# A change to a kernel

A Trainium2 kernel in Tile for eight cores. Each change is traced through the code before it is run; then its result is given, and at the end why.

## The reference

~~~python
import math
import jax, jax.numpy as jnp
from jax import lax
import numpy as np
D_MODEL = 1024
BATCH = 1
SEQ = 2048
DEPTH = 1
HEAD_DIM = 64
CONV_WIDTH = D_MODEL // 2
CONV_GROUPS = CONV_WIDTH // HEAD_DIM
CONV_K = 3
LRU_WIDTH = D_MODEL
LRU_HEADS = LRU_WIDTH // HEAD_DIM
LRU_CONV_K = 4
LRU_C = 8.0
MIX_WIDTH = CONV_WIDTH + LRU_WIDTH
IN_COLS = 3 * CONV_WIDTH + 2 * LRU_WIDTH
D_FF = 4 * D_MODEL
EPS = 1e-6
kernel_name = "hymba_style_shortconv_rglru_block"
def rmsnorm(x, g):
    xf = x.astype(jnp.float32)
    y = xf * lax.rsqrt(jnp.mean(xf * xf, axis=-1, keepdims=True) + EPS)
    return (y * g.astype(jnp.float32)).astype(x.dtype)
def causal_dwconv(x, w):
    k_len = w.shape[0]
    s = x.shape[1]
    xp = jnp.pad(x, ((0, 0), (k_len - 1, 0), (0, 0)))
    y = w[0] * xp[:, 0:s]
    for k in range(1, k_len):
        y = y + w[k] * xp[:, k:k + s]
    return y
def block_diag_linear(x, w, b):
    bt, s, _ = x.shape
    xh = x.reshape(bt, s, LRU_HEADS, HEAD_DIM)
    y = jnp.einsum('bshi,hij->bshj', xh, w).reshape(bt, s, LRU_WIDTH)
    return y + b
def rg_lru(x, w_a, b_a, w_x, b_x, lam):
    r = jax.nn.sigmoid(block_diag_linear(x, w_a, b_a).astype(jnp.float32))
    i = jax.nn.sigmoid(block_diag_linear(x, w_x, b_x).astype(jnp.float32))
    log_a = -LRU_C * r * jax.nn.softplus(-lam.astype(jnp.float32))
    a = jnp.exp(log_a)
    mult = jnp.sqrt(-jnp.expm1(2.0 * log_a))
    bx = mult * (i * x.astype(jnp.float32))
    def combine(lhs, rhs):
        a1, b1 = lhs
        a2, b2 = rhs
        return a1 * a2, a2 * b1 + b2
    _, h = lax.associative_scan(combine, (a, bx), axis=1)
    return h.astype(x.dtype)
def setup_float32(seed: int = 0) -> dict:
    key = jax.random.key(0)
    ks = jax.random.split(key, 20)
    L = DEPTH
    nrm = jax.random.normal
    x = nrm(ks[0], (BATCH, SEQ, D_MODEL), jnp.float32)
    norm_mix_g = 1.0 + 0.02 * nrm(ks[1], (L, D_MODEL), jnp.float32)
    w_in = nrm(ks[2], (L, D_MODEL, IN_COLS), jnp.float32) * D_MODEL ** -0.5
    conv_w = nrm(ks[3], (L, CONV_K, CONV_WIDTH), jnp.float32) * CONV_K ** -0.5
    rnn_conv_w = nrm(ks[4], (L, LRU_CONV_K, LRU_WIDTH), jnp.float32) * LRU_CONV_K ** -0.5
    rnn_conv_b = 0.01 * nrm(ks[5], (L, LRU_WIDTH), jnp.float32)
    w_a = nrm(ks[6], (L, LRU_HEADS, HEAD_DIM, HEAD_DIM), jnp.float32) * HEAD_DIM ** -0.5
    b_a = 0.01 * nrm(ks[7], (L, LRU_WIDTH), jnp.float32)
    w_x = nrm(ks[8], (L, LRU_HEADS, HEAD_DIM, HEAD_DIM), jnp.float32) * HEAD_DIM ** -0.5
    b_x = 0.01 * nrm(ks[9], (L, LRU_WIDTH), jnp.float32)
    a_c = jax.random.uniform(ks[10], (L, LRU_WIDTH), jnp.float32, 0.9, 0.999)
    s = a_c ** (1.0 / LRU_C)
    lru_lambda = jnp.log(s) - jnp.log1p(-s)
    g_norm_conv = 1.0 + 0.02 * nrm(ks[11], (L, CONV_WIDTH), jnp.float32)
    g_norm_rnn = 1.0 + 0.02 * nrm(ks[12], (L, LRU_WIDTH), jnp.float32)
    w_out = nrm(ks[13], (L, MIX_WIDTH, D_MODEL), jnp.float32) * MIX_WIDTH ** -0.5
    norm_mlp_g = 1.0 + 0.02 * nrm(ks[14], (L, D_MODEL), jnp.float32)
    w_mlp_in = nrm(ks[15], (L, D_MODEL, D_FF), jnp.float32) * D_MODEL ** -0.5
    w_mlp_out = nrm(ks[16], (L, D_FF, D_MODEL), jnp.float32) * D_FF ** -0.5
    final_norm_g = 1.0 + 0.02 * nrm(ks[17], (D_MODEL,), jnp.float32)
    return {"x": x, "norm_mix_g": norm_mix_g, "w_in": w_in, "conv_w": conv_w,
            "rnn_conv_w": rnn_conv_w, "rnn_conv_b": rnn_conv_b,
            "w_a": w_a, "b_a": b_a, "w_x": w_x, "b_x": b_x,
            "lru_lambda": lru_lambda, "g_norm_conv": g_norm_conv,
            "g_norm_rnn": g_norm_rnn, "w_out": w_out, "norm_mlp_g": norm_mlp_g,
            "w_mlp_in": w_mlp_in, "w_mlp_out": w_mlp_out,
            "final_norm_g": final_norm_g}
def reference_float32(x, norm_mix_g, w_in, conv_w, rnn_conv_w, rnn_conv_b, w_a, b_a,
              w_x, b_x, lru_lambda, g_norm_conv, g_norm_rnn, w_out,
              norm_mlp_g, w_mlp_in, w_mlp_out, final_norm_g):
    split_pts = [CONV_WIDTH, 2 * CONV_WIDTH, 3 * CONV_WIDTH,
                 3 * CONV_WIDTH + LRU_WIDTH]
    for l in range(DEPTH):
        h = rmsnorm(x, norm_mix_g[l])
        u = jnp.einsum('bsd,dc->bsc', h, w_in[l])
        gate_b, gate_c, v, x_r, g = jnp.split(u, split_pts, axis=-1)
        y_conv = gate_b * causal_dwconv(gate_c * v, conv_w[l])
        xr = causal_dwconv(x_r, rnn_conv_w[l]) + rnn_conv_b[l]
        y_rnn = rg_lru(xr, w_a[l], b_a[l], w_x[l], b_x[l], lru_lambda[l])
        y_rnn = y_rnn * jax.nn.gelu(g)
        y = jnp.concatenate([rmsnorm(y_conv, g_norm_conv[l]),
                             rmsnorm(y_rnn, g_norm_rnn[l])], axis=-1)
        x = x + jnp.einsum('bsc,cd->bsd', y, w_out[l])
        h = rmsnorm(x, norm_mlp_g[l])
        z = jnp.square(jax.nn.relu(jnp.einsum('bsd,df->bsf', h, w_mlp_in[l])))
        x = x + jnp.einsum('bsf,fd->bsd', z, w_mlp_out[l])
    return rmsnorm(x, final_norm_g)
_drawn_inputs = setup_float32
def setup_float32(seed=0):
    import zlib
    import numpy as np
    out = dict(_drawn_inputs(seed))
    spreads = {}
    factors = {'b_a': 28.086,
     'b_x': 21.869,
     'g_norm_conv': 82.129,
     'g_norm_rnn': 62.939,
     'norm_mlp_g': 13.776,
     'final_norm_g': 23.358}
    for name, (base, spread) in spreads.items():
        noise = np.random.default_rng([zlib.crc32(name.encode()), seed]).standard_normal(out[name].shape)
        drawn = base * np.exp(spread * noise) if base else spread * noise
        out[name] = __import__('jax').numpy.asarray(drawn.astype(out[name].dtype))
    for name, factor in factors.items():
        out[name] = (out[name] * factor).astype(out[name].dtype)
    return out
def setup_inputs():
    return {k: jnp.asarray(v).astype(jnp.bfloat16) for k, v in setup_float32(0).items()}
def reference(**inputs):
    out = reference_float32(**{k: v.astype(jnp.float32) for k, v in inputs.items()})
    return jax.tree.map(lambda v: v.astype(jnp.bfloat16), out)
~~~

## The kernel

This version passes the check below.

~~~python
from contextlib import ExitStack
import numpy as np
from concourse import bass, mybir
from concourse.libnrt import (
    PhysicalAddress,
    get_dma_mask_from_physical,
    logical_to_physical_core_id,
)
from concourse.masks import make_identity
F32 = mybir.dt.float32
F32R = mybir.dt.float32r
BF16 = mybir.dt.bfloat16
ACT = mybir.ActivationFunctionType
ALU = mybir.AluOpType
AX = mybir.AxisListType
ENG = mybir.EngineType
D = 1024
T = 256
H = 4
EPS = 1e-6
ALL = [list(range(8))]
LNEXP = "natural_log_exp_and_others"
def input_shard_spec():
    return {}
def _core_table():
    t = np.zeros((8, 128, 65), np.float32)
    for core in range(8):
        t[core, :, 64] = float(core > 0)
        for c in range(core):
            for i in range(8):
                t[core, c * 8 + i, i * 8 + 8 - core + c] = 1.0
    return t
def _send_plan(arm):
    rank = arm.logical % 8
    first = arm.logical - rank
    phys = [logical_to_physical_core_id(first + r, arm.node_id_4 & 1, trn_type="TRN2") for r in range(8)]
    assert phys[rank] % 128 == arm.pa.phys % 128
    masks = [get_dma_mask_from_physical(p, phys[0]) for p in phys]
    return rank, phys[0], [[e for e in range(16) if m >> e & 1] for m in masks]
def kernel(tc, ins, outs):
    nc = tc.nc
    x = ins["x"][0]
    out = outs[0][0]
    w_in = ins["w_in"][0].rearrange("(k p) c -> p k c", p=128)
    w_out = ins["w_out"][0].rearrange("(k p) c -> p k c", p=128)
    w_m1 = ins["w_mlp_in"][0].rearrange("(k p) c -> p k c", p=128)
    w_m2 = ins["w_mlp_out"][0].rearrange("(k p) c -> p k c", p=128)
    table = nc.inline_tensor(_core_table(), name="core_table")
    with (
        tc.sbuf_pool(name="wts", bufs=20) as wpool,
        tc.sbuf_pool(name="const", bufs=1) as cpool,
        tc.sbuf_pool(name="work", bufs=2) as pool,
        tc.psum_pool(name="ps", bufs=8) as pp,
        tc.manual_schedule(engines={ENG.PE, ENG.Activation, ENG.DVE}),
    ):
        def bank(name):
            return pp.tile([128, 512], F32, tag="ps", name=name)
        nc.scalar.preload_act_table_set(LNEXP)
        pid = nc.sync.partition_id()
        big = cpool.tile([128, 32, T], BF16, tag="big", name="big")
        bx, gg, yg, ycn, yc = big[:, 0:8, :], big[:, 8:16, :], big[:, 16:24, :], big[:, 24:28, :], big[:, 28:32, :]
        warm = big[:, 28:30, :].rearrange("p a t -> p (a t)")
        nc.vector.memset(warm, 0.0)
        prms = [cpool.tile([128, 128], BF16, name=f"prm{i}") for i in range(4)]
        for t in prms:
            nc.vector.memset(t[:], 0.0)
        xh = pool.tile([H, D], BF16, tag="o1", bufs=1, name="xh")
        xhs = cpool.tile([128, D // 32], BF16, name="xhs")
        xt = cpool.tile([128, 2, D], BF16, name="xt")
        for b in range(2):
            nc.sync.dma_start(out=xt[:, b, :], in_=x[bass.ds(pid * T + b * 128, 128), :])
        row = {}
        def load_prm(eng, key, ap, g, r):
            n = ap.shape[0] * ap.shape[1] // 128
            eng.dma_start(out=prms[g][r:r + n, :], in_=ap.rearrange("a (k p) -> (a k) p", p=128))
            row[key] = g * 128 + r
            return r + n
        apid = nc.scalar.partition_id()
        halo = x[bass.ds((apid * T + 2048 - H) % 2048, H), :]
        nc.scalar.dma_start(out=xh[:, :], in_=halo)
        nc.scalar.dma_start(out=xhs[:, :], in_=halo.rearrange("h (s f) -> (h s) f", f=D // 32))
        identf = cpool.tile([128, 128], F32, name="identf")
        make_identity(nc, identf[:])
        load_prm(nc.gpsimd, "g_mix", ins["norm_mix_g"], 0, 0)
        bd = {}
        wi = {}
        def load_in(c, hh):
            w = wpool.tile([128, 8, 256], BF16, tag="w", name=f"wi{c}{hh}")
            nc.sync.dma_start(out=w[:], in_=w_in[:, :, c * 512 + hh * 256:c * 512 + (hh + 1) * 256])
            return w
        wi[3, 0] = wpool.tile([128, 8, 256], BF16, tag="w", name="wi30")
        for k in (0, 4):
            nc.sync.dma_start(out=wi[3, 0][:, k:k + 4, :], in_=w_in[:, k:k + 4, 1536:1792])
        for key in ("w_a", "w_x"):
            bd[key] = cpool.tile([128, 8, 128], BF16, name="bd_" + key)
        r = 0
        for g, group in enumerate(((("rw", ins["rnn_conv_w"][0]), ("lam", ins["lru_lambda"]), ("rb", ins["rnn_conv_b"])),
                                   (("b_a", ins["b_a"]), ("b_x", ins["b_x"]), ("cw", ins["conv_w"][0])),
                                   (("g_nc", ins["g_norm_conv"]), ("g_nr", ins["g_norm_rnn"]), ("g_mlp", ins["norm_mlp_g"])))):
            r = 0
            for key, ap in group:
                r = load_prm(nc.gpsimd, key, ap, g + 1, r)
        for key in ("w_a", "w_x"):
            nc.vector.memset(bd[key][:], 0.0)
        def load_bd(key):
            src = ins[key][0].rearrange("(j two) i o -> two i j o", two=2)
            nc.sync.dma_start(out=bd[key][0:64, :, 0:64], in_=src[0])
            nc.sync.dma_start(out=bd[key][64:128, :, 64:128], in_=src[1])
        ctab = cpool.tile([128, 65], F32, name="ctab")
        nc.sync.dma_start(out=ctab[:, :], in_=table[bass.ds(pid, 1), :, :].rearrange("o p c -> (o p) c"))
        wi[1, 0] = load_in(1, 0)
        load_bd("w_a")
        load_bd("w_x")
        wi[3, 1] = load_in(3, 1)
        for c, hh in ((2, 0), (4, 0), (0, 0), (4, 1), (1, 1), (2, 1), (0, 1), (5, 0), (5, 1), (6, 0), (6, 1)):
            wi[c, hh] = load_in(c, hh)
        def load_rows(src, i, name):
            w = wpool.tile([128, 2, 1024], BF16, tag="w", name=name)
            nc.sync.dma_start(out=w[:], in_=src[:, 2 * i:2 * i + 2, :])
            return w
        wo = [load_rows(w_out, i, f"wo{i}") for i in range(6)]
        gfin = {}
        for parts, n in ((1, D), (2, 512), (4, 256)):
            gfin[parts] = cpool.tile([128, n], BF16, name=f"gfin{parts}")
            src = ins["final_norm_g"].rearrange("(h d) -> h d", h=parts)
            m = 128 // parts
            for h in range(parts):
                nc.sync.dma_start(out=gfin[parts][h * m:(h + 1) * m, :], in_=src[h:h + 1, :].broadcast_to([m, n]))
        held = {}
        w1 = []
        def load_w1(lo, hi):
            for i in range(lo, hi):
                w = wpool.tile([128, 8, 256], BF16, tag="w", name=f"w1_{i}")
                ld = nc.sync.dma_start(out=w[:], in_=w_m1[:, :, i * 256:(i + 1) * 256])
                if i == lo and lo:
                    tc.add_manual_dep(ld.ins, held["hin"].ins.name,
                                      mybir.DependencyInfo(mybir.DependencyClass.Sync, mybir.DependencyReason.DATA))
                w1.append(w)
        load_w1(0, 2)
        wps = bank("warm")
        def warm_up(n):
            for _ in range(n):
                nc.tensor.matmul(wps[:], lhsT=warm[:, 0:128], rhs=warm, start=True, stop=True)
        warm_up(8)
        ident = cpool.tile([128, 128], BF16, name="ident")
        nc.vector.tensor_copy(ident[:], identf[:])
        ones = cpool.tile([128, 128], BF16, name="ones")
        nc.vector.memset(ones[:], 1.0)
        epsc = cpool.tile([128, 1], F32, name="epsc")
        nc.vector.memset(epsc[:], EPS)
        ss = cpool.tile([128, 6], F32, name="ss")
        nc.vector.memset(ss[:], 0.0)
        onesf = cpool.tile([128, 128], F32R, name="onesf")
        nc.vector.tensor_copy(onesf[:], ones[:])
        segs = cpool.tile([128, H], F32, name="segs")
        nc.vector.tensor_reduce(segs[:], identf[:].rearrange("a (h s) -> a h s", h=H), axis=AX.X, op=ALU.add)
        pps = pp.tile([128, 4, 128], BF16, tag="ps", name="pps")
        par = cpool.tile([128, 4, 128], F32, name="par")
        def to_cols(g, copy=nc.vector.tensor_copy):
            nc.tensor.transpose(pps[:, g, :], prms[g][:], ident[:])
            copy(par[:, g, 0:(8, 48, 28, 20)[g]], pps[:, g, 0:(8, 48, 28, 20)[g]])
        def col(key, j):
            return cols(key, j, 1)
        def cols(key, j, n):
            g, r = divmod(row[key] + j, 128)
            return par[:, g, r:r + n]
        xps = [pp.tile([128, 2, 512], BF16, tag="ps", name=f"xps{i}") for i in range(4)]
        def turn_rows(b):
            for d in range(8):
                nc.tensor.transpose(xps[d // 2][:, d % 2, H + b * 128:H + (b + 1) * 128], xt[:, b, d * 128:(d + 1) * 128], ident[:])
        turn_rows(0)
        every = [cpool.tile([64, 128], F32, name=f"every{b}") for b in range(2)]
        pay = cpool.tile([128, 2, 2, 4], F32, name="pay")
        junk = pool.tile([128, D], BF16, name="junk", bufs=1)
        junkv = pool.tile([128, D], BF16, tag="ob1", name="junkv", bufs=1)
        dss = cpool.tile([128, H + T], F32R, tag="rc", name="dss")
        rsps = bank("rsps")
        def diag_sum(c0, n, which, src):
            nc.vector.tensor_scalar_mul(dss[:, c0:c0 + n], src, ss[:, which:which + 1])
        def squares(b):
            nc.scalar.activation(junk[:, 0:512], xt[:, b, 0:512], ACT.Square, accum_out=ss[:, b:b + 1])
            nc.vector.scalar_tensor_tensor(junkv[:, 512:D], xt[:, b, 512:D], 1.0, xt[:, b, 512:D], ALU.mult, ALU.mult, accum_out=ss[:, 3 + b:4 + b])
        for b in range(2):
            squares(b)
        to_cols(0, nc.scalar.copy)
        for d in range(8):
            nc.tensor.transpose(xps[d // 2][:, d % 2, 0:H], xh[:, d * 128:(d + 1) * 128], ident[0:H, 0:H])
        turn_rows(1)
        warm_up(2)
        nc.vector.scalar_tensor_tensor(junkv[:, 0:D // 32], xhs[:], 1.0, xhs[:], ALU.mult, ALU.mult, accum_out=ss[:, 5:6])
        diag_sum(0, H, 5, segs[:])
        for b in range(2):
            nc.vector.tensor_add(ss[:, b:b + 1], ss[:, b:b + 1], ss[:, 3 + b:4 + b])
            diag_sum(H + b * 128, 128, b, identf[:])
        prs = [bank(f"xrps{i}") for i in range(2)]
        def first_two(k):
            for i in range(2):
                nc.tensor.matmul(prs[i][:, 0:H + T], lhsT=wi[3, 0][:, k, i * 128:(i + 1) * 128], rhs=xTg[:, k, :],
                                 start=(k == 0), stop=(k == 7))
        xT = cpool.tile([128, 4, T], BF16, name="xT")
        hT = cpool.tile([128, 8, H + T], BF16, tag="e4", name="hT")
        xTg = cpool.tile([128, 8, H + T], BF16, tag="c4", name="xTg")
        rsb = cpool.tile([128, H + T], F32, tag="rstd", name="rsb")
        def turned(k):
            src = xps[k // 2][:, k % 2, 0:H + T]
            if k < 2:
                nc.scalar.activation(xTg[:, k, :], src, ACT.Copy, scale=col("g_mix", k))
            else:
                nc.vector.tensor_scalar_mul(xTg[:, k, :], src, col("g_mix", k))
        for k in range(2):
            turned(k)
            first_two(k)
        nc.tensor.matmul(rsps[:, 0:H + T], lhsT=onesf[:], rhs=dss[:], start=True, stop=True)
        for k in range(2, 8):
            turned(k)
            if k < 3:
                nc.scalar.copy(xT[:, 0:2, :], xps[0][:, :, H:H + T])
        nc.scalar.activation(rsb[:], rsps[:, 0:H + T], ACT.Ln, scale=1.0 / D, bias=epsc[:])
        nc.scalar.activation(rsb[:], rsb[:], ACT.Exp, scale=-0.5)
        def normed(eng, k, n=1):
            return eng.tensor_mul(hT[:, k:k + n, :], xTg[:, k:k + n, :], rsb[:].unsqueeze(1).broadcast_to([128, n, H + T]))
        for k in range(2, 8):
            if k == 4:
                to_cols(1)
            first_two(k)
        nc.vector.tensor_scalar_mul(rsb[:, 0:H], rsb[:, 0:H], ctab[:, 64:65])
        for k in (2, 4, 6):
            last = normed(nc.gpsimd, k, 2)
        normed(nc.vector, 0, 2)
        def small_tile(name, n=8):
            return cpool.tile([128, n], F32, name=name)
        sp4, nsp4, sab, w1p, wm1, lnw, small, neg = (
            small_tile(n) for n in ("sp4", "nsp4", "sab", "w1p", "wm1", "lnw", "small", "neg"))
        hba = small_tile("hba", 16)
        lam = cols("lam", 0, 8)
        rdg = big[:, 22:24, :].rearrange("p a (b t) -> p (a b) t", b=2)
        def tap_diagonal(k):
            nc.scalar.activation(rdg[:, k, :], ident[:], ACT.Copy, scale=col("rw", 8 * k))
        nc.scalar.activation(sab[:], lam, ACT.Abs)
        tap_diagonal(0)
        nc.scalar.activation(sab[:], sab[:], ACT.Exp, scale=-1.0)
        tap_diagonal(1)
        nc.scalar.activation(w1p[:], sab[:], ACT.Copy, bias=1.0)
        tap_diagonal(2)
        nc.scalar.activation(lnw[:], w1p[:], ACT.Ln)
        tap_diagonal(3)
        nc.scalar.copy(xT[:, 2:4, :], xps[1][:, :, H:H + T])
        nc.scalar.preload_act_table(ACT.Tanh)
        softplus = [
            lambda: nc.vector.tensor_scalar(wm1[:], w1p[:], -1.0, 1e-30, ALU.add, ALU.max),
            lambda: nc.vector.reciprocal(wm1[:], wm1[:]),
            lambda: nc.vector.tensor_scalar(neg[:], lam, -4.0, 0.0, ALU.mult, ALU.max),
            lambda: nc.vector.scalar_tensor_tensor(wm1[:], wm1[:], 4.0, sab[:], ALU.mult, ALU.mult),
            lambda: nc.vector.scalar_tensor_tensor(small[:], w1p[:], 1.0, sab[:], ALU.is_equal, ALU.mult),
            lambda: nc.vector.tensor_mul(sp4[:], lnw[:], wm1[:]),
            lambda: nc.vector.scalar_tensor_tensor(neg[:], small[:], 4.0, neg[:], ALU.mult, ALU.add),
            lambda: nc.vector.tensor_add(sp4[:], sp4[:], neg[:]),
            lambda: nc.vector.tensor_scalar_mul(nsp4[:], sp4[:], -1.0),
        ]
        def taps(dst, raw, lo, cols, bias):
            ts = [pool.tile([128, T], BF16, tag=f"tap{k}", name=f"tap{k}") for k in range(4)]
            for k in range(3):
                nc.vector.tensor_scalar_mul(ts[k][:], raw[:, lo + k:lo + k + T], cols[k])
            nc.vector.tensor_scalar(ts[3][:], raw[:, lo + 3:lo + 3 + T], cols[3], bias, ALU.mult, ALU.add)
            nc.vector.tensor_add(ts[1][:], ts[0][:], ts[1][:])
            nc.vector.tensor_add(ts[3][:], ts[2][:], ts[3][:])
            nc.vector.tensor_add(dst, ts[1][:], ts[3][:])
        xr = cpool.tile([128, 8, T], BF16, tag="d4", name="xr")
        raws = {}
        def first_raw(j):
            raws[j] = pool.tile([128, H + T], BF16, tag="raw", bufs=3, name="raw")
            nc.vector.tensor_mul(raws[j][:], prs[j][:, 0:H + T], rsb[:])
        def taps_r(j):
            taps(xr[:, j, :], raws[j], 1, [col("rw", 8 * k + j) for k in range(4)], col("rb", j))
        first_raw(0)
        softplus[0]()
        softplus[2]()
        first_raw(1)
        softplus[1]()
        def conv_first():
            rps = bank("rtaps")
            for k in range(4):
                nc.tensor.matmul(rps[:, 0:T], lhsT=rdg[:, k, :], rhs=raws[0][:, 1 + k:1 + k + T], start=(k == 0), stop=(k == 3))
            for op in softplus[3:5]:
                op()
            nc.vector.tensor_scalar(xr[:, 0, :], rps[:, 0:T], col("rb", 0), None, ALU.add)
            for op in softplus[5:]:
                op()
            taps_r(1)
        cdg = big[:, 16:22, :].rearrange("p a (b t) -> p (a b) t", b=2)
        def diagonals_dve(j):
            for i in range(3 * j, 3 * j + 3):
                nc.vector.tensor_scalar_mul(cdg[:, i, :], ident[:], col("cw", 4 * (i - 3 * j) + j))
        def cw3(j):
            return cols("cw", 0, 12).rearrange("p (k j) -> p k j", j=4)[:, :, j:j + 1]
        def diagonals(j):
            nc.gpsimd.tensor_mul(cdg[:, 3 * j:3 * j + 3, :], ident[:].unsqueeze(1).broadcast_to([128, 3, 128]),
                                 cw3(j).broadcast_to([128, 3, 128]))
        def products(j):
            held["prod", j] = big[:, 16 + 3 * (j % 2):19 + 3 * (j % 2), :]
            w = held["cv", j][:, 2:2 + T]
            win = bass.AP(w.tensor, w.offset, [list(w.ap[0]), [1, 3], [1, T]])
            nc.gpsimd.tensor_mul(held["prod", j], win, cw3(j).broadcast_to([128, 3, T]))
        def add_taps(j):
            pr = held["prod", j]
            nc.vector.tensor_add(yc[:, j, :], pr[:, 0, :], pr[:, 1, :])
            nc.vector.tensor_add(yc[:, j, :], yc[:, j, :], pr[:, 2, :])
            nc.vector.tensor_mul(yc[:, j, :], yc[:, j, :], held["pb", j][:, 0:T])
        def late_cols():
            to_cols(2)
            nc.scalar.mul(hba[:], cols("b_a", 0, 16), 0.5)
        def gemm_in(dst, colstart, lo, src=hT):
            c, o = divmod(colstart, 512)
            hh, o = divmod(o, 256)
            for k in range(8):
                nc.tensor.matmul(dst, lhsT=wi[c, hh][:, k, o:o + 128], rhs=src[:, k, lo:H + T],
                                 start=(k == 0), stop=(k == 7))
        tg = cpool.tile([128, 8, 2, T], BF16, tag="b8", name="tg")
        av = cpool.tile([128, 8, T], F32, tag="a8", name="av")
        m2 = cpool.tile([128, 8, T], BF16, tag="c4", name="m2")
        sta = cpool.tile([128, 8], F32, name="sta")
        y2 = cpool.tile([128, 4, T], BF16, name="y2")
        def tile_r(j):
            if j > 1:
                ps = bank("xrps")
                gemm_in(ps[:, 0:H + T], 1536 + j * 128, 0)
                raws[j] = pool.tile([128, H + T], BF16, tag="raw", bufs=3, name="raw")
                nc.scalar.copy(raws[j][:], ps[:, 0:H + T])
                taps_r(j)
        def gates(j):
            pg = bank("gps")
            nc.tensor.matmul(pg[:, 0:T], lhsT=bd["w_a"][:, j, :], rhs=xr[:, j, :], start=True, stop=True)
            nc.tensor.matmul(pg[:, T:2 * T], lhsT=bd["w_x"][:, j, :], rhs=xr[:, j, :], start=True, stop=True)
            nc.scalar.activation(tg[:, j, 0, :], pg[:, 0:T], ACT.Tanh, scale=0.5, bias=hba[:, j:j + 1], accum_out=sta[:, j:j + 1])
            nc.scalar.activation(tg[:, j, 1, :], pg[:, T:2 * T], ACT.Tanh, scale=0.5, bias=hba[:, 8 + j:9 + j])
            nc.scalar.activation(av[:, j, :], tg[:, j, 0, :], ACT.Exp, scale=nsp4[:, j:j + 1], bias=nsp4[:, j:j + 1])
            if j % 2 == 0:
                held["e2", j // 2] = pool.tile([128, 2, T], BF16, name="e2")
                held["tv", j // 2] = pool.tile([128, 2, T], BF16, name="tv")
            e2, tv = held["e2", j // 2], held["tv", j // 2]
            nc.scalar.activation(tv[:, j % 2, :], tg[:, j, 0, :], ACT.Tanh, scale=sp4[:, j:j + 1], bias=sp4[:, j:j + 1])
            if j < 6:
                nc.gpsimd.tensor_mul(e2[:, j % 2, :], av[:, j, :], av[:, j, :])
            nc.gpsimd.tensor_mul(bx[:, j, :], tg[:, j, 1, :], xr[:, j, :])
            held["bx", j] = nc.gpsimd.tensor_add(bx[:, j, :], bx[:, j, :], xr[:, j, :])
        def post2(j):
            if j == 7:
                nc.vector.tensor_mul(held["e2", j // 2][:], av[:, 6:8, :], av[:, 6:8, :])
            if j % 2:
                nc.vector.scalar_tensor_tensor(m2[:, j - 1:j + 1, :], held["e2", j // 2][:], 1.0, held["tv", j // 2][:], ALU.add, ALU.mult)
        def tile_c(j):
            pc = bank("pgc")
            gemm_in(pc[:, 0:H + T], 512 + j * 128, 0, xTg if j < 2 else hT)
            held["gc", j] = pool.tile([128, H + T], BF16, name="gc")
            if j < 2:
                nc.vector.tensor_mul(held["gc", j][:], pc[:, 0:H + T], rsb[:])
            else:
                nc.vector.tensor_copy(held["gc", j][:], pc[:, 0:H + T])
        def tile_v(j):
            pv = bank("pv")
            gemm_in(pv[:, 0:H + T], 1024 + j * 128, 0)
            cv = pool.tile([128, H + T], BF16, name="cv")
            nc.vector.tensor_mul(cv[:], held["gc", j][:], pv[:, 0:H + T])
            held["cv", j] = cv
        def tile_b(j):
            pb = bank("pgb")
            gemm_in(pb[:, 0:T], j * 128, H)
            if j in (0, 1):
                held["pb", j] = pb
                return
            for k in range(3):
                nc.tensor.matmul(pb[:, T:2 * T], lhsT=cdg[:, 3 * j + k, :], rhs=held["cv", j][:, 2 + k:2 + k + T],
                                 start=(k == 0), stop=(k == 2), skip_group_check=True)
            bs = pool.tile([128, T], BF16, name="bs")
            (nc.vector.tensor_copy if j == 3 else nc.scalar.copy)(bs[:], pb[:, 0:T])
            nc.vector.tensor_mul(yc[:, j, :], bs[:], pb[:, T:2 * T])
        def square_c(j):
            if j < 2:
                nc.vector.tensor_mul(y2[:, j, :], yc[:, j, :], yc[:, j, :])
            else:
                nc.scalar.activation(y2[:, j, :], yc[:, j, :], ACT.Square)
        def tile_g(j):
            if j % 2 == 0:
                held["pg", j // 2] = bank("pgg")
            o = (j % 2) * T
            gemm_in(held["pg", j // 2][:, o:o + T], 2560 + j * 128, H)
        def gelu(q):
            nc.scalar.activation(gg[:, 2 * q:2 * q + 2, :], held["pg", q][:].rearrange("p (a t) -> p a t", a=2), ACT.Gelu_apprx_tanh)
        rc = cpool.tile([128, T], F32, tag="rc", name="rc")
        def conv_norm():
            rcps = bank("rcps")
            for j in range(4):
                nc.tensor.matmul(rcps[:, 0:T], lhsT=ones[:], rhs=y2[:, j, :], start=(j == 0), stop=(j == 3))
            nc.scalar.activation(rc[:], rcps[:, 0:T], ACT.Ln, scale=1.0 / 512, bias=epsc[:])
            nc.scalar.activation(rc[:], rc[:], ACT.Exp, scale=-0.5)
            nc.scalar.preload_act_table(ACT.Gelu_apprx_tanh)
        def scale_conv():
            for j in range(4):
                nc.vector.scalar_tensor_tensor(ycn[:, j, :], yc[:, j, :], col("g_nc", j), rc[:], ALU.mult, ALU.mult)
        def last_gates():
            asum = cpool.tile([128, 8], F32, name="asum")
            nc.vector.scalar_tensor_tensor(asum[:], sta[:], float(T), sp4[:], ALU.add, ALU.mult)
            nc.scalar.activation(pay[:, :, 0, :], asum[:].rearrange("p (b k) -> p b k", b=2), ACT.Exp, scale=-1.0)
            nc.scalar.preload_act_table(ACT.Sqrt)
            post2(7)
        def roots(q):
            nc.scalar.activation(m2[:, 4 * q:4 * q + 4, :], m2[:, 4 * q:4 * q + 4, :], ACT.Sqrt, scale=0.25)
        def scan_two(j0):
            if j0 == 0:
                held["hl"] = cpool.tile([128, 8, T], F32, tag="b8", name="hl")
            hl = held["hl"]
            for j in (j0, j0 + 1):
                (nc.vector if j < 2 else nc.gpsimd).tensor_mul(bx[:, j, :], bx[:, j, :], m2[:, j, :])
            for j in (j0, j0 + 1):
                nc.vector.tensor_tensor_scan(hl[:, j, :], av[:, j, :], bx[:, j, :], 0.0, ALU.mult, ALU.add)
            if j0 % 4:
                nc.vector.tensor_copy(pay[:, j0 // 4, 1, :], hl[:, j0 - 2:j0 + 2, T - 1])
        cH = cpool.tile([128, 2, 32], F32, name="carS")
        ch_ = cpool.tile([128, 32], F32, name="carH")
        carries = ExitStack()
        def send_carry(b):
            cps = bank("cps")
            nc.tensor.transpose(cps[0:8, 0:128], pay[:, b].rearrange("p a k -> p (a k)"), identf[:])
            mine = cpool.tile([8, 128], F32, name=f"mine{b}")
            nc.vector.tensor_copy(mine[:], cps[0:8, 0:128])
            if b == 0:
                held["cc"] = carries.enter_context(tc.collective(replica_groups=ALL, shared_outs=[e[:] for e in every], sems=2))
            cc = held["cc"]
            held["inc", b] = cc.remote_dma_broadcast_einops(every[b][:], mine[:], remote_sem=cc.sems[b], repeat="R p f -> S (R p) f")
            if b:
                for i in range(2):
                    cc.wait_inc(cc.sems[i], held["inc", i], acquire=[every[i][:]])
                carries.close()
        def combine_carries(b):
            hin_ps = bank("hinps")
            nc.tensor.matmul(hin_ps[:, 0:64], lhsT=every[b][:], rhs=ctab[0:64, 0:64], start=True, stop=True)
            nc.vector.tensor_copy(ch_[:], hin_ps[:, 32:64])
            held["hin"] = nc.vector.tensor_tensor_scan(cH[:, b, :], hin_ps[:, 0:32], ch_[:], 0.0, ALU.mult, ALU.add)
        def rstd_bcast(ps, n, name):
            rb = cpool.tile([128, T], F32, tag="rstd", name=name)
            nc.scalar.activation(rb[:], ps, ACT.Ln, scale=1.0 / n, bias=epsc[:])
            nc.scalar.activation(rb[:], rb[:], ACT.Exp, scale=-0.5)
            return rb
        seq = "r0 r1 c0 c1 r2 r3 v0 r4 v1 r5 b0 r6 b1 r7 c2 c3 v2 v3 b2 b3 g0 g1 g2 g3 g4 g5 g6 g7".split()
        fn = {"r": tile_r, "c": tile_c, "v": tile_v, "b": tile_b, "g": tile_g}
        before, after = {}, {}
        for i, s in enumerate(seq):
            n = int(s[1])
            if s[0] == "r":
                after.setdefault({1: 5}.get(n, i + 3), []).append((gates, n))
                if n < 7:
                    before.setdefault({1: 8, 3: 12, 5: 16}.get(n, i + 5), []).insert(0, (post2, n))
            if s[0] == "b":
                late = {0: 10, 1: 13}.get(n)
                if late is not None:
                    after.setdefault(late, []).append((add_taps, n))
                after.setdefault(late or i, []).append((square_c, n))
            if s[0] == "g" and n % 2:
                after.setdefault(max(i, 22 + n // 2), []).append((gelu, n // 2))
        after.setdefault(5, []).append((to_cols, 3))
        after.setdefault(17, []).append((diagonals_dve, 3))
        after.setdefault(17, []).append((last_gates,))
        after.setdefault(18, []).insert(0, (roots, 0))
        after.setdefault(19, []).append((roots, 1))
        after.setdefault(20, []).append((nc.scalar.preload_act_table_set, LNEXP))
        for q in range(4):
            before.setdefault((20, 21, 22, 23)[q], []).append((scan_two, 2 * q))
        after.setdefault(21, []).insert(0, (conv_norm,))
        after.setdefault(23, []).append((send_carry, 0))
        before.setdefault(24, []).append((scale_conv,))
        after.setdefault(25, []).insert(0, (send_carry, 1))
        after.setdefault(2, []).append((late_cols,))
        before.setdefault(3, []).append((conv_first,))
        after.setdefault(6, []).append((products, 0))
        after.setdefault(8, []).append((products, 1))
        after.setdefault(14, []).append((diagonals, 2))
        for i, s in enumerate(seq):
            for f, *n in before.get(i, []):
                f(*n)
            fn[s[0]](int(s[1]))
            for f, *n in after.get(i, []):
                f(*n)
        nc.scalar.preload_act_table_set(LNEXP)
        x2b = cpool.tile([128, 8, T], BF16, tag="e4", name="x2b")
        xc = cpool.tile([128, 8, T], BF16, name="xc")
        def conv_half(ps, d, first, resid):
            ds_ = slice(d * 128, (d + 1) * 128)
            if resid:
                for b in range(2):
                    nc.tensor.matmul(ps[:, b * 128:(b + 1) * 128], lhsT=xt[:, b, ds_], rhs=ident[:], start=(b == 0 and first), stop=False,
                                     skip_group_check=True)
            for k in range(4):
                nc.tensor.matmul(ps[:, 0:T], lhsT=wo[k // 2][:, k % 2, ds_], rhs=ycn[:, k, :], start=(k == 0 and not resid), stop=(k == 3),
                                 skip_group_check=True)
        yq = {}
        def recur(j):
            hs = pool.tile([128, T], BF16, bufs=3, name="hs")
            nc.vector.tensor_tensor_scan(hs[:], av[:, j, :], bx[:, j, :], cH[:, j // 4, 8 * (j % 4) + 7:8 * (j % 4) + 8], ALU.mult, ALU.add)
            yy = pool.tile([128, T], BF16, tag=f"tap{j % 4}", name="yy")
            nc.vector.tensor_mul(yy[:], hs[:], gg[:, j, :])
            held["yy", j] = yy
            if j == 7:
                square(j)
            nc.scalar.activation(yg[:, j, :], yy[:], ACT.Copy, scale=col("g_nr", j))
        def square(j):
            yy = held["yy", j]
            yq[j] = pool.tile([128, T], BF16, bufs=5, name="yq")
            if j >= 6:
                nc.scalar.activation(yq[j][:], yy[:], ACT.Square)
                return
            nc.gpsimd.tensor_mul(yq[j][:], yy[:], yy[:])
            if j % 2:
                nc.gpsimd.tensor_add(yq[j][:], yq[j][:], yq[j - 1][:])
        for d in range(8):
            ps = bank("wops")
            conv_half(ps, d, True, d > 3)
            if d < 4:
                nc.vector.tensor_add(xc[:, d, :], ps[:, 0:T], xT[:, d, :])
            else:
                nc.scalar.copy(xc[:, d, :], ps[:, 0:T])
            if d == 0:
                combine_carries(0)
            if d in (1, 3):
                recur(d // 2)
            if d == 4:
                combine_carries(1)
        load_w1(2, 16)
        w2 = [load_rows(w_m2, i, f"w2_{i}") for i in range(16)]
        accs = [bank(f"acc{i}") for i in range(4)]
        rrps = bank("rrps")
        def sums(j):
            nc.tensor.matmul(rrps[:, 0:T], lhsT=ones[:], rhs=yq[j][:], start=(j == 1), stop=(j == 7))
        sums_at = {(3, 2): 1, (4, 4): 3, (5, 2): 5, (5, 3): 6, (5, 5): 7}
        square(0)
        square(1)
        def rnn_half(j, lo, hi):
            for d in range(lo, hi):
                nc.tensor.matmul(accs[d // 2][:, (d % 2) * T:(d % 2 + 1) * T],
                                 lhsT=wo[2 + j // 2][:, j % 2, d * 128:(d + 1) * 128], rhs=yg[:, j, :],
                                 start=(j == 0 and d % 2 == 0), stop=(j == 7), skip_group_check=True)
                if (j, d) in sums_at:
                    sums(sums_at[j, d])
        for j in range(6):
            recur(j + 2)
            if j < 5:
                square(j + 2)
            if j < 4:
                nc.scalar.activation(x2b[:, j, :], xc[:, j, :], ACT.Copy, scale=col("g_mlp", j))
            rnn_half(j, 0, 8)
        rnn_half(6, 0, 4)
        rnn_half(7, 0, 2)
        rnn_half(6, 4, 8)
        rnn_half(7, 2, 8)
        rr = rstd_bcast(rrps[:, 0:T], 1024, "rr")
        for j in range(4, 8):
            nc.scalar.activation(x2b[:, j, :], xc[:, j, :], ACT.Copy, scale=col("g_mlp", j))
        x2g = cpool.tile([128, 8, T], BF16, tag="d4", name="x2g")
        def gated(dst, d, scale):
            acc = accs[d // 2][:, (d % 2) * T:(d % 2 + 1) * T]
            if scale is None:
                nc.vector.tensor_mul(dst, rr[:], acc)
            else:
                nc.vector.scalar_tensor_tensor(dst, acc, scale, rr[:], ALU.mult, ALU.mult)
        for d in range(9):
            if d < 8:
                gated(x2g[:, d, :], d, col("g_mlp", d))
            if d != 1:
                e = max(d - 1, 0)
                nc.vector.tensor_add(x2g[:, e, :], x2g[:, e, :], x2b[:, e, :])
        for d in range(8):
            gated(x2b[:, d, :], d, None)
            nc.vector.tensor_add(x2b[:, d, :], x2b[:, d, :], xc[:, d, :])
        zs = [cpool.tile([128, 16, T], BF16, tag=t, name="z" + t) for t in ("a8", "b8")]
        def z(f):
            return zs[f // 16][:, f % 16, :]
        def m1(ps, f, k, **kw):
            i = f % 2
            nc.tensor.matmul(ps[:, i * T:(i + 1) * T], lhsT=w1[f // 2][:, k, i * 128:(i + 1) * 128], rhs=x2g[:, k, :], **kw)
        def relu2(ps, f):
            rl = pool.tile([128, 2, T], BF16, tag="e2", name="rl")
            nc.scalar.activation(rl[:], ps[:].rearrange("p (a t) -> p a t", a=2), ACT.Relu)
            nc.vector.tensor_mul(zs[f // 16][:, f % 16:f % 16 + 2, :], rl[:], rl[:])
        NF = 6
        pss = [bank(f"m1a{i}") for i in range(NF // 2)]
        for k in range(8):
            for f in range(NF):
                m1(pss[f // 2], f, k, start=(k == 0 and f % 2 == 0), stop=(k == 7), skip_group_check=True)
        for f in range(0, NF, 2):
            relu2(pss[f // 2], f)
        blocks = [(0, 128, 1), (128, 64, 2), (192, 32, 4), (224, 32, 4)]
        x2t = [cpool.tile([128, D], BF16, tag="c4", name="x2t0")]
        x2t += [cpool.tile([128, D // p], BF16, name=f"x2t{i}") for i, (_, _, p) in enumerate(blocks) if 0 < i < 3]
        s2 = cpool.tile([128, 3], F32, name="s2")
        s2r = cpool.tile([128, 2], F32R, name="s2r")
        r2 = cpool.tile([128, 3], F32, name="r2")
        comb, combr = {}, {}
        def tokens(i):
            t0, m, p = blocks[i]
            n = D // p
            if p == 1:
                ps = pp.tile([128, D], BF16, tag="ps", name="x2ps")
                for d in range(8):
                    nc.tensor.transpose(ps[:, d * 128:(d + 1) * 128], x2b[:, d, t0:t0 + m], ident[:])
            else:
                ps = bank("x2q")
                for d in range(n // 128):
                    for h in range(p):
                        nc.tensor.matmul(ps[h * m:(h + 1) * m, d * 128:(d + 1) * 128],
                                         lhsT=x2b[:, h * n // 128 + d, t0:t0 + m], rhs=ident[:], start=True, stop=True)
                if p not in comb:
                    comb[p] = cpool.tile([128, p, m], F32, name=f"comb{p}")
                    nc.vector.tensor_reduce(comb[p][:, 0, :], identf[:].rearrange("a (h t) -> a t h", h=p), axis=AX.X, op=ALU.add)
                    for h in range(1, p):
                        nc.vector.tensor_copy(comb[p][:, h, :], comb[p][:, 0, :])
                    combr[p] = cpool.tile([128, p, m], F32R, name=f"combr{p}")
                    nc.vector.tensor_copy(combr[p][:], comb[p][:])
            nc.vector.tensor_copy(x2t[i][:], ps[:, 0:n])
            with nc.allow_low_precision(reason="piece sums enter one matmul as float32r"):
                nc.scalar.activation(junk[:, 0:n], x2t[i][:], ACT.Square, accum_out=s2r[:, i - 1:i] if i else s2[:, 0:1])
        LAST = blocks[-1][0]
        r2l = cpool.tile([128, T - LAST], F32, name="r2l")
        sq = cpool.tile([128, 8, T - LAST], BF16, name="sq")
        def square_last():
            nc.vector.tensor_mul(sq[:], x2b[:, :, LAST:T], x2b[:, :, LAST:T])
        def sum_last():
            ps = bank("sqps")
            for d in range(8):
                nc.tensor.matmul(ps[:, 0:T - LAST], lhsT=ones[:], rhs=sq[:, d, :], start=(d == 0), stop=(d == 7))
            nc.vector.tensor_scalar(r2l[:], ps[:, 0:T - LAST], 1.0 / D, EPS, ALU.mult, ALU.add)
            nc.vector.reciprocal(r2l[:], r2l[:])
        def over_pieces(ps, p, v):
            nc.tensor.matmul(ps, lhsT=combr[p][:].rearrange("a h t -> a (h t)"), rhs=v, start=True, stop=True)
        for f in range(NF, 32, 2):
            ps = bank("m1ps")
            for i in range(2):
                for k in range(8):
                    m1(ps, f + i, k, start=(k == 0), stop=(k == 7))
            relu2(ps, f)
            if f in (10, 12, 14):
                tokens((f - 10) // 2)
            if f == 16:
                square_last()
            if f == 20:
                sum_last()
            if f == 22:
                ps = bank("s2ps")
                over_pieces(ps[:, 0:1], 2, s2r[:, 0:1])
                over_pieces(ps[:, 1:2], 4, s2r[:, 1:2])
                nc.vector.tensor_copy(s2[:, 1:3], ps[:, 0:2])
                nc.vector.tensor_scalar(r2[:], s2[:], 1.0 / D, EPS, ALU.mult, ALU.add)
                nc.vector.reciprocal(r2[:], r2[:])
        zl = [zs[i][:, :, LAST:T] for i in range(2)]
        for i in range(2):
            nc.vector.tensor_mul(zl[i], zl[i], r2l[:].unsqueeze(1).broadcast_to([128, 16, T - LAST]))
        gat0 = wpool.tile([128, 8, D], BF16, tag="gat0", bufs=1, name="gat0")
        gats = cpool.tile([128, 8, D], BF16, tag="big", name="gats")
        gat = [gat0[:], gats[64:128], gats[0:32], gats[32:64]]
        with tc.collective(replica_groups=ALL, shared_outs=gat, sems=4) as cc:
            def ship(i, ob):
                t0, m, p = blocks[i]
                rows = out.rearrange("(r t) d -> r t d", r=8)[:, t0:t0 + m]
                for arm in tc.SwitchCoreId([ENG.Pool], n=512):
                    rank, dst, masks = _send_plan(arm)
                    pa = PhysicalAddress.from_phys(dst)
                    if rank == 0:
                        cc.wait_entry_barrier(synchronizes=[gat[i]])
                        cc.wait_inc(cc.sems[i], sum(len(e) for e in masks[1:]), acquire=[gat[i]])
                    elif p == 1:
                        cc.remote_dma(gat[i][:, rank, :], ob[:], remote_sem=cc.sems[i], pid=pa.pnc, routing_id=pa.rid,
                                      dma_engine_mask=sum(1 << e for e in masks[rank]))
                    else:
                        n = len(masks[rank]) // p
                        cc.remote_dma_fused([
                            bass.RemoteDMATransfer(
                                dma_engine_mask=sum(1 << e for e in masks[rank][h * n:(h + 1) * n]),
                                srcs=[ob[h * m:(h + 1) * m, :]],
                                dsts=[bass.Dst(gat[i][:, rank, h * D // p:(h + 1) * D // p],
                                               rid=pa.rid, pnc=pa.pnc, write_sem=cc.sems[i].sem)],
                                alu_op=bass.HOSTGEN_ALU_COPY)
                            for h in range(p)])
                with tc.If(pid == 0):
                    nc.sync.dma_start(out=rows[0].rearrange("t (h d) -> h t d", h=p), in_=ob[:])
                    nc.sync.dma_start(out=rows[1:8].rearrange("r t d -> t r d"), in_=gat[i][:, 1:8, :])
            def finish(i, o, so):
                p = blocks[i][2]
                rf = pool.tile([128, 1], F32, name="rf")
                if p > 1:
                    pq = bank("pq")
                    over_pieces(pq[:, 0:1], p, so[:])
                    so = pq
                nc.scalar.activation(rf[:], so[:, 0:1], ACT.Ln, scale=1.0 / D, bias=epsc[:])
                nc.scalar.activation(rf[:], rf[:], ACT.Exp, scale=-0.5)
                ob = pool.tile([128, D // p], BF16, tag=f"ob{p}", bufs=1 if p == 1 else 2, name="ob")
                if i < len(blocks) - 1:
                    nc.vector.scalar_tensor_tensor(ob[:], o[:], rf[:], gfin[p][:], ALU.mult, ALU.mult)
                else:
                    n = D // p // 2
                    nc.scalar.activation(ob[:, 0:n], o[:, 0:n], ACT.Copy, scale=rf[:])
                    nc.vector.tensor_scalar_mul(ob[:, n:], o[:, n:], rf[:])
                ship(i, ob)
            pending = None
            for bi, (t0, m, p) in enumerate(blocks):
                n = min(D // p, 512)
                groups = D // p // n
                if bi < 3:
                    o = pool.tile([128, D // p], F32, tag={1: "o1", 2: "yv", 4: "hl"}[p], bufs=1 if p == 1 else 2, name="o")
                so = pool.tile([128, 2], F32 if p == 1 else F32R, tag=f"so{p}", name="so")
                for g in range(groups):
                    ps = bank("m2ps")
                    gs = slice(g * n, (g + 1) * n)
                    last = bi == len(blocks) - 1
                    if last:
                        for h in range(p):
                            for d in range(n // 128):
                                nc.tensor.matmul(ps[h * m:(h + 1) * m, d * 128:(d + 1) * 128], lhsT=x2b[:, h * n // 128 + d, t0:t0 + m],
                                                 rhs=ident[:], start=(d == 0), stop=False, skip_group_check=True)
                    for f in range(32):
                        for h in range(p):
                            nc.tensor.matmul(ps[h * m:(h + 1) * m, 0:n], lhsT=z(f)[:, t0:t0 + m],
                                             rhs=w2[f // 2][:, f % 2, h * n + g * n:h * n + (g + 1) * n],
                                             start=(f == 0 and not last), stop=(f == 31), skip_group_check=last)
                        if f == 16 and pending is not None:
                            finish(*pending)
                            pending = None
                    if last:
                        o = ps[:, 0:n]
                    else:
                        nc.vector.scalar_tensor_tensor(o[:, gs], ps[:, 0:n], r2[:, bi:bi + 1], x2t[bi][:, gs], ALU.mult, ALU.add)
                    with nc.allow_low_precision(reason="piece sums enter one matmul as float32r"):
                        nc.scalar.activation(junk[:, gs], o[:, gs], ACT.Square, accum_out=so[:, g:g + 1])
                    if last:
                        og = pool.tile([128, n], F32, tag="e2", name="og")
                        nc.vector.tensor_mul(og[:], ps[:, 0:n], gfin[p][:])
                        o = og
                if groups > 1:
                    nc.vector.tensor_add(so[:, 0:1], so[:, 0:1], so[:, 1:2])
                pending = (bi, o, so[:, 0:1])
            finish(*pending)
~~~

## The check

Each version is built for the chip and then run in the instruction-level simulator with its race detector on. The run must end, and the outputs must be finite and agree with the reference within bounds. A version can fail by a data race, a semaphore race, a deadlock, NaN or inf, wrong values, a read of memory that it has not written, or a refusal by the build. The simulator fills memory that was never written with NaN and refuses most reads of bytes that still belong to an earlier tile. Tile gives a tile its slot at its first write; tiles of one tag take their slots in the order in which the code first writes them, while other ready work may be reordered; a deadlock over slots is found when the kernel is built.

## Change 1, to the kernel above

~~~diff
--- before.py
+++ after.py
@@ -365,7 +365,7 @@
         def tile_b(j):
             pb = bank("pgb")
             gemm_in(pb[:, 0:T], j * 128, H)
-            if j in (0, 1):
+            if j in (0,):
                 held["pb", j] = pb
                 return
             for k in range(3):
@@ -451,7 +451,7 @@
                 if n < 7:
                     before.setdefault({1: 8, 3: 12, 5: 16}.get(n, i + 5), []).insert(0, (post2, n))
             if s[0] == "b":
-                late = {0: 10, 1: 13}.get(n)
+                late = {0: 11}.get(n)
                 if late is not None:
                     after.setdefault(late, []).append((add_taps, n))
                 after.setdefault(late or i, []).append((square_c, n))
@@ -472,7 +472,7 @@
         after.setdefault(2, []).append((late_cols,))
         before.setdefault(3, []).append((conv_first,))
         after.setdefault(6, []).append((products, 0))
-        after.setdefault(8, []).append((products, 1))
+        after.setdefault(8, []).append((diagonals, 1))
         after.setdefault(14, []).append((diagonals, 2))
         for i, s in enumerate(seq):
             for f, *n in before.get(i, []):
~~~

### Trace

1. The diff, hunk by hunk.
   - `tile_b`: only j=0 now parks its bank in `held["pb", j]`. j=1 falls through to three diagonal matmuls on `cdg[:, 3:6, :]` and `held["cv", 1]` into `pb[:, T:2*T]`, then `bs` and `yc[:, 1, :]`.
   - Schedule table: `late = {0: 11}`. `add_taps(0)` and `square_c(0)` move from after index 10 to after index 11; `add_taps(1)` is gone, and `square_c(1)` runs after b1's own index, 12.
   - After index 8: `(products, 1)` becomes `(diagonals, 1)`, a GpSimd write of `cdg[:, 3:6, :]` in place of `big[:, 19:22, :]`.

2. Positions in `seq`: r0=0, r1=1, c0=2, c1=3, r2=4, r3=5, v0=6, r4=7, v1=8, r5=9, b0=10, r6=11, b1=12, r7=13, c2=14, c3=15, v2=16, v3=17, b2=18, b3=19.

3. Does the new j=1 path of `tile_b` have its inputs? `held["cv", 1]` is set by v1 at 8 and b1 comes at 12. The "cv" tag has two buffers: cv0 at 6, cv1 at 8, cv2 at 16, so cv1 survives. `cdg[:, 3:6, :]` is written by `diagonals(1)` at 8. Its operands are `ident` and `cw3(1)`, columns of `par` group 2 filled by `late_cols` after index 2 (rows 16 to 27, and 28 are copied). All lie in SBUF, so GpSimd may read them. Inputs are present.

4. Does the second group in bank `pb` damage the gate half? The gemm on `[:, 0:T]` finishes with k=7 before the tap group's `start`. The PSUM page of the Trainium skill says that flag clears bits over the bank and leaves data, so columns 0 to 255 keep their values. `bs` takes the gate half through `nc.scalar.copy`, and the multiply reads just one PSUM tensor, `pb[:, T:2*T]`. Legal.

5. Does anything still ask for the removed names? `held["pb", 1]` and `held["prod", 1]` are used only by `add_taps(1)`, which is no longer scheduled. `square_c(1)` at 12 follows `tile_b(1)`, which wrote `yc[:, 1, :]`. Nothing dangles.

6. Which bytes does `diagonals(1)` write? `cdg = big[:, 16:22, :].rearrange("p a (b t) -> p (a b) t", b=2)` cuts each 256-element row into two 128-element blocks. Counting elements from the start of `big[:, 16, :]`:
   - `cdg[:, 3:6]` is 384 to 767.
   - `products(0)` writes `big[:, 16 + 3 * (j % 2):19 + 3 * (j % 2), :]` with j=0, rows 16 to 18, elements 0 to 767.
   - The old `products(1)` wrote rows 19 to 21, 768 to 1535, apart from the former.
   - `diagonals(2)` covers 768 to 1151 and `diagonals_dve(3)` 1152 to 1535, both clear of it.
   So the new write lies wholly inside the product buffer of tile 0.

7. Are the products of tile 0 still live then? `products(0)` is issued after 6, `diagonals(1)` after 8, and `add_taps(0)` after 11. The reader is `nc.vector.tensor_add(yc[:, j, :], pr[:, 0, :], pr[:, 1, :])`, then `pr[:, 2, :]`. `pr[:, 0]` is 0 to 255, intact. `pr[:, 1]` is 256 to 511, of which 384 to 511 (tokens 128 to 255) now hold diagonal block 3. `pr[:, 2]` is 512 to 767, now diagonal blocks 4 and 5. Even at the old index 10, the read would come after the write at 8. The suspicion stands.

8. Would this appear as a race instead? All accesses are on one tile, `big`, and Tile orders read after write and write after write by trace order: the DVE read waits for the last writer, `diagonals(1)`. The two Pool writes cover the same partitions on each core. The accesses are ordered; the order itself loses the data. No slot changes hands, since `big` is one live tile, and every byte has been written, so no stale-tile read or NaN arises.

9. Size of the error: conv channels 0 to 127 lose tap 2 (weight on the current token) for all 256 tokens and tap 1 for half. In their place stand mostly zeros, with a `conv_w` entry on the diagonal. Those wrong values go through `square_c(0)` into `conv_norm`, changing the rms for all 512 channels, and through `scale_conv` with `g_norm_conv`, scaled by 82, into `w_out`. A quarter of a dominant branch is wrong on every core.

10. PSUM slots with `add_taps(0)` one item later: bank b0 lives from index 10 through r6's bank and its `gates` bank, well short of eight allocations. No deadlock follows.

11. Weighing: the build and the ordering hold; the one fault is that `diagonals(1)` overwrites two thirds or so of `held["prod", 0]` before `add_taps(0)` reads it, certain on every schedule. The forecast is finite, wrong values.

Verdict before the run: it gives wrong values (chance of passing: 3 in 100).

### Result

The version gave wrong values.

~~~text
AssertionError: relative error 2.583013e-01 > 2e-2
assert 0.25830130257930106 < 0.02
~~~

## Trying a fix

Steps 6, 7 and 9 already found this: the relative error 2.583013e-01 against 2e-2 fits `diagonals(1)` overwriting `held["prod", 0]` before `add_taps(0)`. The two need disjoint rows; moving the products to free rows 19 to 21 leaves the `cdg` indexing and the schedule alone.

~~~diff
--- before.py
+++ after.py
@@ -298,5 +298,5 @@
                                  cw3(j).broadcast_to([128, 3, 128]))
         def products(j):
-            held["prod", j] = big[:, 16 + 3 * (j % 2):19 + 3 * (j % 2), :]
+            held["prod", j] = big[:, 19:22, :]
             w = held["cv", j][:, 2:2 + T]
             win = bass.AP(w.tensor, w.offset, [list(w.ap[0]), [1, 3], [1, T]])
~~~

The products of tile 0 now fill elements 768 to 1535, clear of 384 to 767 written by `diagonals(1)`. `add_taps(0)` after index 11 precedes `diagonals(2)` after 14 and `diagonals_dve(3)` after 17, which reuse those rows. `rdg` starts at row 22. SBUF and PSUM totals stay the same. The remaining risk is a fault in the new tap group of b1 hidden by the first, which is unlikely because b2 and b3 use the same form. Chance of passing: 95 in 100.

The patched version was refused by the build.

~~~text
(Matmult: I-1501)Source Kernel "test_kernel:timed_kernel"File "kernel.py",line 632 [INTERNAL_ERROR] [NCC_IXCG864] ISA check failed - Please open a support ticket at https:/issues/new. You may also be able to obtain more information using the 'XLA_IR_DEBUG' and 'XLA_HLO_DEBUG' environment variables.
~~~

### A second try, on top of the first

The run gives no new value error, so it does not show whether the first patch cures the overlap; its cause is not contradicted. The message shows another fault: an ISA check refuses `Matmult: I-1501` at line 632. Counted from the diff's line numbers, 632 is the matmul in `over_pieces`. It multiplies F32R `combr[p]` by one F32R column, `s2r[:, 0:1]`, `s2r[:, 1:2]` or `so[:]`, into one PSUM column. The message names no rule; likely the one-column float32r form is what the check rejects, since `rsps` uses 260 columns. Neither change 1 nor the first patch edits this line. A repair must give the matmul an accepted form. Plain F32, as in `combine_carries`, serves all three callers, whereas widening to two columns would read unwritten `so[:, 1:2]`.

~~~diff
--- before.py
+++ after.py
@@ -592,7 +592,7 @@
         x2t += [cpool.tile([128, D // p], BF16, name=f"x2t{i}") for i, (_, _, p) in enumerate(blocks) if 0 < i < 3]
         s2 = cpool.tile([128, 3], F32, name="s2")
-        s2r = cpool.tile([128, 2], F32R, name="s2r")
+        s2r = cpool.tile([128, 2], F32, name="s2r")
         r2 = cpool.tile([128, 3], F32, name="r2")
-        comb, combr = {}, {}
+        comb = {}
         def tokens(i):
             t0, m, p = blocks[i]
@@ -613,6 +613,4 @@
                     for h in range(1, p):
                         nc.vector.tensor_copy(comb[p][:, h, :], comb[p][:, 0, :])
-                    combr[p] = cpool.tile([128, p, m], F32R, name=f"combr{p}")
-                    nc.vector.tensor_copy(combr[p][:], comb[p][:])
             nc.vector.tensor_copy(x2t[i][:], ps[:, 0:n])
             with nc.allow_low_precision(reason="piece sums enter one matmul as float32r"):
@@ -630,5 +628,5 @@
             nc.vector.reciprocal(r2l[:], r2l[:])
         def over_pieces(ps, p, v):
-            nc.tensor.matmul(ps, lhsT=combr[p][:].rearrange("a h t -> a (h t)"), rhs=v, start=True, stop=True)
+            nc.tensor.matmul(ps, lhsT=comb[p][:].rearrange("a h t -> a (h t)"), rhs=v, start=True, stop=True)
         for f in range(NF, 32, 2):
             ps = bank("m1ps")
@@ -705,5 +703,5 @@
                 if bi < 3:
                     o = pool.tile([128, D // p], F32, tag={1: "o1", 2: "yv", 4: "hl"}[p], bufs=1 if p == 1 else 2, name="o")
-                so = pool.tile([128, 2], F32 if p == 1 else F32R, tag=f"so{p}", name="so")
+                so = pool.tile([128, 2], F32, tag=f"so{p}", name="so")
                 for g in range(groups):
                     ps = bank("m2ps")
~~~

All operands of `over_pieces` become plain F32, with the same 0 and 1 weights and the same sums, so line 632 no longer asks for a float32r instruction. Dropping `combr` frees SBUF and adds no PSUM bank. The products stay in rows 19 to 21. The risk is that the refused rule was not about float32r columns, since the message does not name it, or that a different matmul is refused next; that risk is moderate. Chance of passing: 80 in 100.

The patched version passed the check.

The run confirms that with both patches the build accepts the kernel and the outputs agree; the patched version was not run on a chip. Moving the products cures the overlap and keeps the change. The second patch gives up float32r for the piece sums; its hunks were not tested apart, and its reading of the ISA message was a guess: the starting kernel passed with the same `over_pieces`. Two `reason=` strings still say float32r.

## Why change 1 failed

Two views of one tile share bytes. Tile keeps the accesses to those bytes in traced order, and here that is the losing order. A chip running the ordered program would get the same wrong data (not run).

In the starting kernel the lines of `products(0)` stood too; there `products(1)` used rows 19 to 21 and `diagonals(2)` began at element 768, so nothing wrote over rows 16 to 18 before their reader.

The runs also showed a refusal of a matmul by the build, at the line that the second try counted to `over_pieces`. The last run shows that plain F32 operands there are accepted. It does not show the rule that was broken. The form of one float32r column cannot by itself be the whole of it, for the starting kernel has the same line and operands and passed. What made the build refuse it after the first patch is not shown by the printed lines.

The trace in hindsight. The forecast was right. Step 6 decided it, by placing `cdg[:, 3:6]` inside the products' range; step 7 set the write at 8 before the read at 11. Step 11 is false: "overwrites two thirds or so" should be one half, 384 of 768 elements, as step 7's own ranges give. Step 5's "used only by" holds for the printed code: only `add_taps` reads `held["pb", j]` and `held["prod", j]`. The result bears out step 8, no race reported, and step 10's conclusion, no deadlock. Step 10 names the wrong `gates` bank, however: the one taken while bank b0 is held is that of `gates(4)`, traced after index 10, and r6's own `gates(6)` comes only after index 14. The count of two further banks stands. Step 9's size of error was an estimate. The refusal of a matmul, which the trace did not foresee, appeared only in the version after the first patch; the patched version passed.

To carry over. When a change switches one index from one scratch view to another of the same tile, reduce both views to element ranges and check each new write against every range still awaiting a later read, and each later write against the new range until its own last read.
